# A change to a kernel

A Trainium2 kernel in raw Bass. Each change is traced through the code before it is run; then its result is given, and at the end why.

## The inputs

From the reference program:

~~~python
D_MODEL = 1024
BATCH = 1
SEQ = 256
DEPTH = 2
N_MIXERS = 2
N_GLA_LAYERS = (DEPTH + 1) // 2
N_ATTN_LAYERS = DEPTH // 2
GRID_W = 64
GLA_HEADS = 4
GLA_KEY_DIM = D_MODEL // 2
GLA_VAL_DIM = D_MODEL
GLA_DK = GLA_KEY_DIM // GLA_HEADS
GLA_DV = GLA_VAL_DIM // GLA_HEADS
GLA_GATE_RANK = 16
GLA_GATE_NORMALIZER = 16.0
GLA_CHUNK = 64
GLA_IN_DIM = 2 * GLA_KEY_DIM + 2 * GLA_VAL_DIM + 2 * GLA_GATE_RANK
ATTN_HEAD_DIM = 128
ATTN_Q_HEADS = D_MODEL // ATTN_HEAD_DIM
ATTN_KV_HEADS = 2
ATTN_GROUP = ATTN_Q_HEADS // ATTN_KV_HEADS
ATTN_QKV_DIM = (ATTN_Q_HEADS + 2 * ATTN_KV_HEADS) * ATTN_HEAD_DIM
QUERY_BLOCK = 128
ROPE_THETA = 10000.0
ROPE_PAIRS_PER_AXIS = ATTN_HEAD_DIM // 4
D_FF = 2816
CONV_WIDTH = 3
NORM_EPS = 1e-6
N_A = (DEPTH + 1) // 2
N_B = DEPTH // 2
WIDTH = 3 * D_MODEL // 2
LRU_HEADS = 12
LRU_BLOCK = WIDTH // LRU_HEADS
CONV_A = 4
CONV_B = 3
LRU_C = 8.0
_drawn_inputs = setup_inputs
def setup_inputs(seed=0):
    out = dict(first_inputs(seed))
    for name, value in second_inputs(seed + 1).items():
        if name != "x":
            out[name + "_2"] = value
    return out
def setup_inputs(seed=0):
    import zlib
    import numpy as np
    out = dict(_drawn_inputs(seed))
    spreads = {}
    factors = {'norm_mix': 3.498,
     'norm_ffn': 4.679,
     'gla_norm': 7.648,
     'attn_q_norm': 8.0,
     'attn_k_norm': 8.0,
     'ffn_b_conv': 4.774,
     'norm_g_2': 3.184,
     'a_conv_b_2': 9.587,
     'a_gate_b_2': 33.029,
     'final_g_2': 8.026}
    for name, (base, spread) in spreads.items():
        noise = np.random.default_rng([zlib.crc32(name.encode()), seed]).standard_normal(out[name].shape)
        drawn = base * np.exp(spread * noise) if base else spread * noise
        out[name] = __import__('jax').numpy.asarray(drawn.astype(out[name].dtype))
    for name, factor in factors.items():
        out[name] = (out[name] * factor).astype(out[name].dtype)
    return out
~~~

## The kernel

This version passes the check below. Parts that the changes do not touch are left out, as marked.

~~~python
import math
from contextlib import ExitStack
import numpy as np
import concourse.bass as bass
from concourse import mybir
P = 128
D = 1024
S = 256
T = S // P
KC = D // P
EPS = 1e-6
GLA_HEADS, GLA_DK, GLA_DV, GLA_RANK, CHUNK = 4, 128, 256, 16, 64
GLA_KEYS = GLA_HEADS * GLA_DK
GATE_NORM = 16.0
Q_HEADS, KV_HEADS, HD = 8, 2, 128
# ... lines 16 to 18 left out
LRU_HEADS = WIDTH // P
LRU_C = 8.0
UNIT = 2048
RAW = 3
RING = 6
FFN_ITERS = D_FF // 256
LRU_ITERS = LRU_HEADS // 2
# ... lines 26 to 28 left out
FFN_UNITS = 3 * FFN_ITERS
# ... lines 30 to 32 left out
U_LRU = U_FFN[1] + FFN_UNITS
U_SC = U_LRU + 3 * LRU_ITERS
# ... lines 35 to 38 left out
NORMS = ["mix0", "turn", "ffn0", "mix1", "ffn1", "lru", "sc"]
# ... lines 40 to 42 left out
C_LCONV = C_GB + 2 * GLA_HEADS
C_LGB = C_LCONV + 5 * LRU_HEADS
C_LAM = C_LGB + 2 * LRU_HEADS
C_SCONV = C_LAM + LRU_HEADS
N_PAR = C_SCONV + 3 * SC_ITERS
# ... lines 48 to 50 left out
    g, f, first, full = 0, 0, {}, {}
# ... lines 52 to 56 left out
        first[name], full[name] = g, f + 1
        g, f = g + banks, f + signals
    return first, full
# ... lines 60 to 70 stand in the diff
    return base + k if e == 0 else base + 3 * e - 1 + k
def ffn_unit(base, e, k):
    return up_unit(base, e, k) - (e == FFN_ITERS - 1)
MOVED = {base + FFN_UNITS - 5 + n: base + FFN_UNITS - 5 + m for base in U_FFN for n, m in ((0, 1), (1, 2), (2, 0))}
LRU_UNIT = lru_plan()
BRANCH_BANK, GATE_BANK, HEAD_BANKS = 0, 2, (1, 3)
SCORE_BANKS = [GEN["kv"] % 4, (GEN["kv"] + 1) % 4]
# ... lines 78 to 85 stand in the diff
NTH = {n: i for i, n in enumerate(NORMS)}
HALVES = 2 * T
FRONT = {n: i + 2 * (i > 0) for i, n in enumerate(NORMS)}
HI = {n: (1 + KC) * i - (KC if i else 0) for i, n in enumerate(NORMS)}
LO = KC
WARM = 29
N_CONSTS = 2
COPIES = 3
RANKS = COPIES * 2 * GLA_RANK
STEP_FFN = [0, FFN_ITERS]
STEP_LRU = 2 * FFN_ITERS
STEP_SC = STEP_LRU + LRU_ITERS + 1
SUM_FFN = [0, 2 * FFN_ITERS - 1]
SUM_SC = 2 * (2 * FFN_ITERS - 1)
RMS = {"mix0": 0, "gla": 2, "k": 4, "q": 5}
ROOTS = ["ffn0", "mix1", "ffn1", "lru", "sc", "final"]
SUMS = {"mix0": 0, "gla": 4, "ffn0": 6, "mix1": 10, "ffn1": 14, "lru": 18, "sc": 22, "final": 26}
class Chain:
    def __init__(self, eng, sem):
        self.eng, self.sem, self.n, self.per, self.i = eng, sem, 0, 0, 0
    def mark(self, ins):
        ins.then_inc(self.sem, 1)
        self.n += 1
    def wait(self):
        self.eng.wait_ge(self.sem, self.n + self.per * self.i)
# ... lines 111 to 115 left out
def two_block_kernel(nc, x_in, stream, par_in, row_in, wr_in, gup_in, gatew_in, rope_in, out):
# ... lines 117 to 119 left out
    with ctx:
        def sem(name):
            return ctx.enter_context(nc.semaphore(name))
# ... lines 123 to 129 left out
        raw = put("raw", [P, RAW, UNIT])
        w_hi = put("w_hi", [P, RING, UNIT], f32r)
        w_lo = put("w_lo", [P, RING, UNIT], f32r)
# ... lines 133 to 135 left out
        par = put("par", [P, N_PAR])
# ... lines 137 to 147 left out
        stat, mean, rstd = (put(n, [P, 20]) for n in ("stat", "mean", "rstd"))
        sp4, sp8, lam_e, lam_s, lam_q, lam_p = (put(n, [P, LRU_HEADS]) for n in ("sp4", "sp8", "lam_e", "lam_s", "lam_q", "lam_p"))
        xn_at = top
        xn = put("xn", [P, T, D])
        a_hi = put("a_hi", [P, 2, 2, S], f32r)
        a_lo = put("a_lo", [P, 2, 2, S], f32r)
# ... lines 154 to 185 left out
        xc, gg, rg, ig, ug, iu = stage(stage_at, gatew_at, *((n, [P, 2, S]) for n in ("xc", "gg", "rg", "ig", "ug", "iu")))
        xb, sgate, su, aa = stage(xn_at, xn_at + 4 * T * D, *((n, [P, 2, S]) for n in ("xb", "sgate", "su", "aa")))
        yy, actl = ig, iu
        pp, ct, sgs, ys, acts = stage(stage_at, gatew_at, *((n, [P, S]) for n in ("pp", "ct", "sgs", "ys", "acts")))
        ring = ctx.enter_context(nc.psum_tensor("ring", [P, 4, 512], f32))
        acc = ctx.enter_context(nc.psum_tensor("acc", [P, T, D], f32))
# ... lines 192 to 194 left out
        bank_done = sem("bank_done")
# ... lines 196 to 198 left out
        raw_loaded = [sem(f"raw_loaded{s}") for s in range(RAW)]
        hi_split = sem("hi_split")
        lo_split = sem("lo_split")
        used = sem("used")
        filled = sem("filled")
        ring_free = sem("ring_free")
        acc_free = [sem(f"acc_free{t}") for t in range(T)]
# ... lines 206 to 214 stand in the diff
        h_lo_ready = sem("h_lo_ready")
        heads_hi_ready = sem("heads_hi_ready")
        made = sem("made")
# ... lines 218 to 223 left out
        gate_ready = sem("gate_ready")
        act_ready = sem("act_ready")
        a_hi_ready, a_lo_ready = sem("a_hi_ready"), sem("a_lo_ready")
# ... lines 227 to 238 left out
        ri_ready, tanh_ready, decay_ready, sqrt_ready = (sem(n) for n in ("ri_ready", "tanh_ready", "decay_ready", "sqrt_ready"))
# ... lines 240 to 242 left out
        branch_free = sem("branch_free")
        conv_ready = sem("conv_ready")
        gate_free = sem("gate_free")
# ... lines 246 to 249 left out
        def turned_at(name, t, kc, n=1):
# ... lines 251 to 269 left out
        def _(sp):
# ... lines 271 to 293 left out
            for base in U_FFN:
                end = base + FFN_UNITS - 5
# ... lines 296 to 377 left out
        def _(act):
            own = Chain(act, act_own)
            def split(u, i=0, half=False):
                n = UNIT // 2 if half else UNIT
                act.wait_ge(raw_loaded[u % RAW], 16 * (u // RAW + 1) + 16 * (RING // RAW) * i)
                if u >= RING:
                    act.wait_ge(used, u - RING + 1 + RING * i)
                nc.scalar.activation(w_hi[:, u % RING, 0:n], raw[:, u % RAW, 0:n], ACT.Copy).then_inc(hi_split, 1)
# ... lines 386 to 388 left out
            def sums(t, name, halves=(0, 1)):
                for half in halves:
                    if name != "mix0":
                        act.wait_ge(*((half_added, T * LAYERS.index(name) + t + 1), (acc_free[t], FREED[name]))[half])
                    at = slice(half * 512, (half + 1) * 512)
                    squared_x = rtmp[:, at] if (name, t) == ("ffn1", 0) else xn[:, t, at]
                    nc.scalar.activation(squared_x, x[:, t, at], ACT.Square, scale=D ** -0.5,
                                         accum_out=stat[:, 2 * t + half:2 * t + half + 1]).then_inc(sumsq, 1)
            def rooted(name, t):
                n = T * ROOTS.index(name) + t
                act.wait_ge(half_ready, n + 1)
                act.wait_ge(sumsq, SUMS[name] + 2 * t + 2)
                nc.scalar.activation(root[:, n:n + 1], stat[:, 2 * t + 1:2 * t + 2], ACT.Sqrt, bias=half_mean[:, t:t + 1]).then_inc(root_ready, 1)
            def root_table(name):
                n = T * len(ROOTS) + ROOTS.index(name)
                nc.scalar.activation(root[:, n:n + 1], ident[:, 0:1], ACT.Sqrt)
            def high(name, t, kc):
                c = C_GAMMA[name] + kc
                return nc.scalar.activation(h_hi[:, kc, t * P:(t + 1) * P], turned_at(name, t, kc), ACT.Copy, scale=par[:, c:c + 1])
            def turned0(name):
                act.wait_ge(x_turned, HALVES * NTH[name] + 2)
                for kc in range(4, KC):
                    last = high(name, 0, kc)
                last.then_inc(h_hi_ready, 1)
            def turned1(name):
                for kc in range(KC):
                    if kc % 4 == 0:
                        act.wait_ge(x_turned, HALVES * NTH[name] + 3 + kc // 4)
                    high(name, 1, kc).then_inc(h_hi_ready, 1)
            def early_boundary(name, u):
                sums(0, name)
                rooted(name, 0)
                sums(1, name, (0,))
                turned0(name)
# ... lines 423 to 438 stand in the diff
                sums(t, "mix0")
            act.wait_ge(consts_loaded, 16 * N_CONSTS)
            nc.scalar.activation(copies(wr_hi), wr[:, :, :].unsqueeze(2).to_broadcast([P, KC, COPIES, 2 * GLA_RANK]),
                                 ACT.Copy).then_inc(wr_hi_ready, 1)
# ... lines 443 to 447 left out
            nc.scalar.activation(lam_e[:, :], lam_p[:, :], ACT.Exp, scale=-1.0).then_inc(lam_ready, 1)
            split(2)
            act.wait_ge(gup_loaded, 16 * COPIES)
            nc.scalar.activation(gup[:, :, :], gup_raw[:, :, :], ACT.Copy).then_inc(gup_hi_ready, 1)
# ... lines 452 to 557 left out
            def squares(t, half):
# ... lines 559 to 567 left out
                at = slice(half * 512, (half + 1) * 512)
                nc.scalar.activation(squared(t)[:, at], acc[:, t, at], ACT.Square).then_inc(sq_ready, 1)
            def exps2(n):
# ... lines 571 to 575 left out
                for k in range(2):
                    h = 2 * j + k
                    nc.scalar.activation(pm[:, n % 2, k, :], ring[:, SCORE_BANKS[n % 2], k * S:(k + 1) * S], ACT.Exp,
                                         bias=nb[:, n % 2, k:k + 1], scale=rstd[:, Q_HEADS * t + h:Q_HEADS * t + h + 1],
# ... lines 580 to 639 left out
            def branch_taken(j):
                act.wait_ge(used, LRU_UNIT["x", j] + 1)
                if j == 0:
                    nc.scalar.activation(xb[:, :, :], ring[:, 0:2, S:2 * S], ACT.Copy).then_inc(branch_crossed, 1)
                else:
                    act.wait_ge(conv_ready, j)
                    nc.scalar.activation(xb[:, :, :], ring[:, BRANCH_BANK, :].rearrange("p (k s) -> p k s", k=2),
                                         ACT.Copy).then_inc(branch_free, 1)
            def gates(e):
                for k in range(2):
                    act.wait_ge(filled, FULL["lru"] + 2 * e + k)
                    for r, buf in ((0, rg), (1, ig)):
                        c = C_LGB + 2 * (2 * e + k) + r
# ... lines 653 to 669 stand in the diff
                    act.wait_ge(sp4_ready, 1)
                for k in range(2):
                    h = 2 * e + k
                    nc.scalar.activation(ug[:, k, :], rg[:, k, :], ACT.Tanh, scale=sp4[:, h:h + 1]).then_inc(tanh_ready, 1)
            def lru_taps(j):
                if j:
                    act.wait_ge(branch_used, j)
                act.wait_ge(branch_free, j + 1)
                for k in range(2):
                    c = C_LCONV + 5 * (2 * j + k)
                    last = nc.scalar.activation(xc[:, k, :], xb[:, k, :], ACT.Identity,
                                                scale=par[:, c + 3:c + 4], bias=par[:, c + 4:c + 5])
                last.then_inc(taps_ready, 1)
            def decays(e):
# ... lines 684 to 693 stand in the diff
                    nc.scalar.activation(gg[:, :, :], ring[:, 2:4, S:2 * S], ACT.Copy).then_inc(gate_crossed, 1)
                    act.wait_ge(gate_summed, 1)
                    gate = gg[:, :, :]
                else:
                    act.wait_ge(gate_free, j)
                    gate = ring[:, GATE_BANK, :].rearrange("p (k s) -> p k s", k=2)
                nc.scalar.activation(sgate[:, :, :], gate, ACT.Sigmoid).then_inc(gate_ready, 1)
            def act_high(e):
                act.wait_ge(act_ready, STEP_LRU + e + 1)
                act.wait_ge(used, LRU_UNIT["d", e - 2] + 1 if e >= 2 else U_LRU)
                nc.scalar.activation(a_hi[:, e % 2, :, :], actl[:, :, :], ACT.Copy).then_inc(a_hi_ready, 1)
            for j in range(LRU_ITERS):
                e, plan = j - 1, LRU_AHEAD[j]
                branch_taken(j)
                if j:
# ... lines 709 to 746 stand in the diff
                crossed(up_unit(U_SC, e, 0) + 1 + 6 * i, 0)
                if splits and not first:
                    split(U_SC + 5 + 3 * e, i, half=sc_half(U_SC + 5 + 3 * e))
                act.wait_ge(pp_ready, e + 1 + 2 * i)
                nc.scalar.activation(ct[:, :], pp[:, :], ACT.Identity, scale=par[:, bass.ds(c + 2, 1)], bias=0.0).then_inc(taps_ready, 1)
# ... lines 752 to 757 left out
                else:
                    act.wait_ge(used, up_unit(U_SC, e, 1) + 1)
                    gate = ring[:, 2, S:2 * S]
                nc.scalar.activation(sgs[:, :], gate, ACT.Silu).then_inc(gate_ready, 1)
                act.wait_ge(act_ready, STEP_SC + e + 1 + 2 * i)
# ... lines 763 to 778 left out
        def _(dve):
            own = Chain(dve, dve_own)
            def split(u, i=0, half=False):
                n = UNIT // 2 if half else UNIT
# ... lines 783 to 803 stand in the diff
                        inverted(name, t)
                else:
                    dve.wait_ge(rms_ready, RMS[name] + t + 1)
                at = slice(half * 512, (half + 1) * 512)
                nc.vector.tensor_scalar(xn[:, t, at], x[:, t, at], rstd[:, t:t + 1], None, ALU.mult).then_inc(xn_ready, 1)
            def front(name, t=0, b=0):
                c = C_GAMMA[name] + 4 * b
                dve.wait_ge(x_turned, HALVES * NTH[name] + 2 * t + b + 1)
                nc.vector.tensor_tensor(h_hi[:, 4 * b:4 * b + 4, t * P:(t + 1) * P],
                                        turned_at(name, t, 4 * b, 4).rearrange("p (k s) -> p k s", k=4),
                                        par[:, c:c + 4].unsqueeze(2).to_broadcast([P, 4, P]), ALU.mult).then_inc(h_front, 1)
# ... lines 815 to 827 left out
            def low_of(name, t, b):
                if (t, b) == (0, 0):
                    dve.wait_ge(h_front, FRONT[name] + 1)
                else:
                    dve.wait_ge(h_hi_ready, HI[name] + 1 + (4 * b + 4 if t else 0))
                for kc in range(4 * b, 4 * b + 4):
                    c = C_GAMMA[name] + kc
                    part = slice(t * P, (t + 1) * P)
                    last = nc.vector.scalar_tensor_tensor(out=h_lo[:, kc, part], in0=turned_at(name, t, kc), scalar=par[:, c:c + 1],
                                                          in1=h_hi[:, kc, part].bitcast(f32), op0=ALU.mult, op1=ALU.subtract)
                    if kc % 2 == 1:
                        last.then_inc(h_lo_ready, 1)
            def residual(layer, units, t, halves=(0, 1)):
                for half in halves:
                    if (t, half) != (T - 1, 1):
                        dve.wait_ge(bank_done, (2 * T - 1) * (layer - 1) + 2 * t + half + 1)
                    else:
                        dve.wait_ge(used, units)
# ... lines 846 to 863 stand in the diff
                for half in range(2):
                    normed(name, 0, half)
                residual(layer, units, 1, (0,))
                front(name)
                low_of(name, 0, 0)
                residual(layer, units, 1, (1,))
                low_of(name, 0, 1)
                for half in range(2):
                    normed(name, 1, half)
# ... lines 873 to 879 stand in the diff
                                        ALU.add).then_inc(summed, 1)
            def two(bank):
# ... lines 882 to 893 left out
            nc.vector.tensor_tensor(copies(wr_lo), wr[:, :, :].unsqueeze(2).to_broadcast([P, KC, COPIES, 2 * GLA_RANK]),
                                    copies(wr_hi).bitcast(f32), ALU.subtract).then_inc(wr_lo_ready, 1)
# ... lines 896 to 956 left out
            for d in range(2):
# ... lines 958 to 962 left out
                for h in range(GLA_HEADS):
                    order = slice(None) if d == 0 else slice(S - 1, None, -1)
# ... lines 965 to 967 left out
            def differences(h):
                for d in range(2):
                    by_chunk = la[:, d, h, :].rearrange("p (c n) -> p c n", n=CHUNK)
                    end = by_chunk[:, :, CHUNK - 1:CHUNK] if d == 0 else by_chunk[:, :, 0:1]
# ... lines 972 to 1014 left out
            for t in range(T):
                dve.wait_ge(rms_ready, RMS["gla"] + t + 1)
                for h in range(GLA_HEADS):
                    at = slice(h * GLA_DV, (h + 1) * GLA_DV)
# ... lines 1019 to 1134 left out
            for t in range(T):
                scale = rstd[:, 16 + t * KV_HEADS:16 + (t + 1) * KV_HEADS].unsqueeze(2).to_broadcast([P, KV_HEADS, HD])
# ... lines 1137 to 1260 left out
            def scanned(e, k):
                own.mark(nc.vector.tensor_tensor_scan(out=yy[:, k, :], data0=aa[:, k, :], data1=iu[:, k, :], initial=0.0,
                                                      op0=ALU.mult, op1=ALU.add))
            def decayed(e):
                dve.wait_ge(branch_used, e + 1)
                dve.wait_ge(decay_ready, 2 * e + 2)
                own.mark(nc.vector.scalar_tensor_tensor(out=iu[:, :, :], in0=aa[:, :, :], scalar=1.0, in1=iu[:, :, :],
                                                        op0=ALU.add, op1=ALU.mult))
                own.wait()
            def recurrence(e):
                decayed(e)
                dve.wait_ge(sqrt_ready, e + 1)
                own.mark(nc.vector.tensor_tensor(iu[:, :, :], su[:, :, :], iu[:, :, :], ALU.mult))
                own.wait()
# ... lines 1275 to 1280 stand in the diff
                if j == 0:
                    dve.wait_ge(gate_crossed, 1)
                    nc.vector.tensor_tensor(gg[:, :, :], ring[:, 2:4, 0:S], gg[:, :, :], ALU.add).then_inc(gate_summed, 1)
                    dve.wait_ge(gate_summed, 1)
                    gate = gg[:, :, :]
                else:
                    dve.wait_ge(act_ready, STEP_LRU + j)
                    gate = two(GATE_BANK)
                dve.wait_ge(gate_ready, STEP_LRU + j + 1)
                nc.vector.tensor_tensor(gg[:, :, :], gate, sgate[:, :, :], ALU.mult).then_inc(gate_free, 1)
            def act_low(e):
                dve.wait_ge(a_hi_ready, STEP_LRU + e + 1)
                nc.vector.tensor_tensor(a_lo[:, e % 2, :, :], actl[:, :, :], a_hi[:, e % 2, :, :].bitcast(f32),
                                        ALU.subtract).then_inc(a_lo_ready, 1)
            for j in range(LRU_ITERS):
                e, plan = j - 1, LRU_AHEAD[j]
# ... lines 1297 to 1341 stand in the diff
                dve.wait_ge(summed, SUM_SC + 2 * e + 1 + 4 * i)
                nc.vector.tensor_tensor(pp[:, :], usum[:, 0, 0, :], usum[:, 0, 1, :], ALU.mult).then_inc(pp_ready, 1)
                if splits:
                    split(U_SC + 4 + 3 * e, i, half=sc_half(U_SC + 4 + 3 * e))
                dve.wait_ge(taps_ready, 2 * STEP_LRU + LRU_ITERS + e + 1 + 2 * i)
# ... lines 1347 to 1349 left out
                own.mark(nc.vector.scalar_tensor_tensor(out=ct[:, 2:S], in0=pp[:, 0:S - 2], scalar=par[:, bass.ds(c, 1)],
                                                        in1=ct[:, 2:S], op0=ALU.mult, op1=ALU.add))
                if splits:
                    summing(SUM_SC + 2 * e + 2 + 4 * i, 1)
                    dve.wait_ge(summed, SUM_SC + 2 * e + 2 + 4 * i)
                    branch = usum[:, 1, 0, :]
                else:
                    dve.wait_ge(gate_ready, STEP_SC + e)
                    branch = ring[:, 2, 0:S]
                own.wait()
                own.mark(nc.vector.tensor_tensor(ys[:, :], branch, ct[:, :], ALU.mult))
                dve.wait_ge(gate_ready, STEP_SC + e + 2 * i)
                own.wait()
                nc.vector.tensor_tensor(acts[:, :], ys[:, :], sgs[:, :], ALU.mult).then_inc(act_ready, 1)
                if splits:
                    split(U_SC + 5 + 3 * e, i, half=sc_half(U_SC + 5 + 3 * e))
                dve.wait_ge(a_hi_ready, STEP_SC + e + 1 + 2 * i)
                nc.vector.tensor_tensor(a_lo[:, e % 2, 0, :], acts[:, :], a_hi[:, e % 2, 0, :].bitcast(f32),
                                        ALU.subtract).then_inc(a_lo_ready, 1)
# ... lines 1369 to 1382 left out
            for t in range(T):
                inverted("final", t)
                nc.vector.scalar_tensor_tensor(out=xn[:, t, :], in0=x[:, t, :], scalar=rstd[:, t:t + 1],
                                               in1=row[:, R_FINAL:R_FINAL + D], op0=ALU.mult, op1=ALU.mult).then_inc(out_ready, 1)
        @block.tensor
        def _(pe):
            PARTS = ((0, 0), (0, 1), (1, 0))
            h_parts, w_parts, a_parts = (h_hi, h_lo), (w_hi, w_lo), (a_hi, a_lo)
            def ready(u, i=0):
                pe.wait_ge(lo_split, u + 1 + RING * i)
# ... lines 1393 to 1410 stand in the diff
            def has_high(name, t, kc):
                if t == 1 and name == "mix0":
                    if kc % 4 == 0:
# ... lines 1414 to 1420 left out
            def has_low(name, kc):
                pe.wait_ge(h_lo_ready, LO * NTH[name] + kc + 1)
            def has_low_of(name, t, kc):
                if kc % 2 == 0:
                    pe.wait_ge(h_lo_ready, LO * NTH[name] + 4 * t + kc // 2 + 1)
            def merged(u, k, i=0, done=None):
# ... lines 1427 to 1429 left out
                for f in range(2):
                    for kc in range(KC):
                        lo = kc * 256 + f * P
                        nc.tensor.matmul(ring[:, 2 * k + f, :], w_hi[:, u % RING, lo:lo + P], hh[:, kc, :, :],
                                         start=kc == 0, stop=False, skip_group_check=True)
                    for kc in range(KC):
                        lo = kc * 256 + f * P
# ... lines 1437 to 1443 stand in the diff
                        both = ring[:, 2 * k + f, :].rearrange("p (c s) -> p c s", c=2)[:, :, t * P:(t + 1) * P]
                        last = nc.tensor.matmul(both, w_hi[:, (u + k) % RING, lo:lo + P], hh[:, kc, :, t * P:(t + 1) * P],
                                                start=first, stop=end, skip_group_check=True)
                    return last
                for b in range(2):
# ... lines 1449 to 1455 stand in the diff
                            high_weights(k, kc, 0, first=kc == 0)
                for k in range(2):
                    ready(u + k)
                    for kc in range(KC):
# ... lines 1460 to 1467 left out
                    last.then_inc(used, 1)
            def wide(u, b, i=0, g=None, free=None):
                ready(u, i)
                if free is not None:
                    pe.wait_ge(*free)
                if g is not None:
                    bank(g, i)
                slot = u % RING
                for f in range(2):
                    for kc in range(KC):
                        for n, (a, c) in enumerate(PARTS):
                            lo = kc * 256 + f * P
                            last = nc.tensor.matmul(ring[:, b, f * S:(f + 1) * S], w_parts[a][:, slot, lo:lo + P],
                                                    h_parts[c][:, kc, :], start=kc == 0 and n == 0,
                                                    stop=kc == KC - 1 and n == 2, skip_group_check=True)
                last.then_inc(used, 1)
            def tall(u, lhs, kcs, first, end, i=0, layer_ends=False, tiles=range(T), halves=(0, 1)):
                ready(u, i)
                slot = u % RING
                for t in tiles:
                    for half in halves:
                        for j, kc in enumerate(kcs):
                            for n, (a, c) in enumerate(PARTS):
                                last = nc.tensor.matmul(acc[:, t, half * 512:(half + 1) * 512], lhs(a, kc, t),
                                                        w_parts[c][:, slot, j * D + half * 512:j * D + (half + 1) * 512],
                                                        start=first and j == 0 and n == 0,
                                                        stop=end and j == len(kcs) - 1 and n == 2, skip_group_check=True)
                        if layer_ends and (t, half) != (T - 1, 1):
# ... lines 1496 to 1523 stand in the diff
                for n in range(4):
                    tall(u0 + n, of_h, (2 * n, 2 * n + 1), first=n == 0, end=n == 3)
# ... lines 1526 to 1539 left out
            def product(u, b, a, c):
                for kc in range(KC):
                    if (u, c) == (U_Q, 1):
                        has_low("mix0", kc)
                    for f in range(2):
                        lo = kc * 256 + f * P
                        last = nc.tensor.matmul(ring[:, b, f * S:(f + 1) * S], w_parts[a][:, u % RING, lo:lo + P], h_parts[c][:, kc, :],
                                                start=(kc, f, a, c) == (0, 0, 0, 0), stop=(kc, a) == (KC - 1, 1), skip_group_check=True)
                return last
# ... lines 1549 to 1600 left out
            for t in range(T):
                for h in range(GLA_HEADS):
                    if (t, h) == (0, 0):
                        pe.wait_ge(ring_free, GEN["att"] + 2 * GLA_HEADS)
                    at = slice(h * GLA_DV, (h + 1) * GLA_DV)
                    far = (1 - t) * P
                    nc.tensor.matmul(o_of(t, h), qT[:, h, t * P:(t + 1) * P], v[:, t, at], start=True, stop=False,
                                     skip_group_check=True)
# ... lines 1609 to 1624 left out
            def ffn(n, after):
# ... lines 1626 to 1632 left out
                def down(e, u, i=0, end=False, tiles=range(T), halves=(0, 1)):
                    pe.wait_ge(a_lo_ready, J + e + 1 + 2 * i)
                    tall(u, lambda a, kc, t: a_parts[a][:, e % 2, kc, t * P:(t + 1) * P], (0, 1), (e, i) == (0, 0), end, i,
                         layer_ends=end, tiles=tiles, halves=halves)
# ... lines 1637 to 1815 left out
            def gates(e):
                pe.wait_ge(conv_ready, e + 1)
                if e:
                    pe.wait_ge(ri_ready, 2 * e)
                else:
                    pe.wait_ge(gate_summed, 1)
                for k in range(2):
                    for r in range(2):
                        last = nc.tensor.matmul(ring[:, HEAD_BANKS[k], r * S:(r + 1) * S],
# ... lines 1825 to 1844 stand in the diff
                        wide(up_unit(U_SC, e, k), 2, free=(summed, SUM_SC + 2 * e))
                    else:
                        merged(up_unit(U_SC, e, k), k, i, done=SUM_SC + 2 * e + k - 1 + 4 * i)
# ... lines 1848 to 1855 stand in the diff
                for e in (2, 3):
                    sc_up(e, i)
                    sc_down(e - 1, U_SC + 3 * e + 1, i)
# ... lines 1859 to 1867 left out
def tiles(a, n=P):
    return np.asarray(a).reshape(-1, n).T
def weight_stream(w):
    tile = lambda first, m: list(range(first + m * P, first + (m + 1) * P))
    units = []
    gla = w["gla_w_in"][0]
    for first in (0, GLA_KEYS):
        for n in range(2):
            units.append(wide_unit(gla, list(range(first + 256 * n, first + 256 * (n + 1)))))
    for first in (2 * GLA_KEYS, 2 * GLA_KEYS + D):
# ... lines 1878 to 1893 left out
    lru_in, lru_down = w["a_w_in_2"][0], tall_units(w["a_w_out_2"][0], 256)
    lru = {}
# ... lines 1896 to 1959 left out
~~~

## The check

Each version is built for the chip and then run in the instruction-level simulator with its race detector on. The run must end, and the outputs must be finite and agree with the reference within bounds. A version can fail by a data race, a semaphore race, a deadlock, NaN or inf, wrong values, a read of memory that it has not written, or a refusal by the build. The simulator fills memory that was never written with NaN and refuses most reads of bytes that still belong to an earlier tile.

## Change 1, to the kernel above

~~~diff
--- before.py
+++ after.py
@@ -60,11 +60,13 @@
 GEN, FULL = generations()
 def lru_plan():
     units, u = {}, U_LRU
-    for j in range(LRU_ITERS + 2):
-        for kind, e in (("x", j), ("g", j), ("d", j - 2)):
-            if 0 <= e < LRU_ITERS:
-                units[kind, e] = u
-                u += 1
+    order = [("x", 0), ("g", 0), ("x", 1)]
+    for j in range(1, LRU_ITERS + 2):
+        order += [("x", j + 1), ("g", j), ("d", j - 2)]
+    for kind, e in order:
+        if 0 <= e < LRU_ITERS:
+            units[kind, e] = u
+            u += 1
     assert u == U_SC
     return units
 def up_unit(base, e, k):
@@ -78,8 +80,8 @@
 TURNED_BANKS = [(GEN["kv"] + 2) % 4, (GEN["kv"] + 3) % 4]
 PAIRS = Q_HEADS // 2
 STEPS = T * PAIRS
-LRU_AHEAD = [([5], [6], [7]), ([8], [9], []), ([10], [11], [12]), ([13], [14], [15]), ([16], [17], [18]),
-             ([], [], []), ([], [], [19])]
+LRU_AHEAD = [([5], [6], []), ([7], [8], []), ([9], [10], []), ([11], [12], [13]), ([14], [15], [16]),
+             ([17], [18], [19])]
 LRU_AHEAD = [[[U_LRU + u for u in units] for units in step] for step in LRU_AHEAD]
 FREED = {"ffn0": 1, "mix1": 2, "ao": 3, "ffn1": 4, "lru": 5, "sc": 6, "final": 7}
 LAYERS = ["ffn0", "mix1", "ffn1", "lru", "sc", "final"]
@@ -206,9 +208,8 @@
         sumsq = sem("sumsq")
         head_sumsq = sem("head_sumsq")
         rms_ready = sem("rms_ready")
-        half_ready, root_ready, inverse_ready = sem("half_ready"), sem("root_ready"), sem("inverse_ready")
+        half_ready, root_ready = sem("half_ready"), sem("root_ready")
         xn_ready = sem("xn_ready")
-        xn_front = sem("xn_front")
         x_turned = sem("x_turned")
         h_front = sem("h_front")
         h_hi_ready = sem("h_hi_ready")
@@ -423,16 +424,6 @@
                 sums(1, name, (1,))
                 rooted(name, 1)
                 split(u)
-                turned1(name)
-            def late_boundary(name):
-                sums(0, name)
-                rooted(name, 0)
-                sums(1, name, (0,))
-                act.wait_ge(inverse_ready, 1)
-                nc.scalar.activation(xn[:, 0, 512:D], x[:, 0, 512:D], ACT.Copy, scale=rstd[:, 0:1]).then_inc(xn_front, 1)
-                sums(1, name, (1,))
-                rooted(name, 1)
-                turned0(name)
                 turned1(name)
             for t in range(T):
                 act.wait_ge(x_loaded[t], 16)
@@ -653,17 +644,6 @@
                         last = nc.scalar.activation(buf[:, k, :], ring[:, HEAD_BANKS[k], r * S:(r + 1) * S],
                                                     ACT.Sigmoid, bias=par[:, c:c + 1])
                         own.mark(last) if r == 0 else last.then_inc(ri_ready, 1)
-            def last_gates(e):
-                act.wait_ge(decay_ready, 2 * e)
-                for r, buf in ((0, rg), (1, ig)):
-                    if r:
-                        act.wait_ge(act_ready, STEP_LRU + e)
-                    for k in range(2):
-                        act.wait_ge(filled, FULL["lru"] + 2 * e + k)
-                        c = C_LGB + 2 * (2 * e + k) + r
-                        last = nc.scalar.activation(buf[:, k, :], ring[:, HEAD_BANKS[k], r * S:(r + 1) * S],
-                                                    ACT.Sigmoid, bias=par[:, c:c + 1])
-                        own.mark(last) if r == 0 else last.then_inc(ri_ready, 1)
             def tanhs(e):
                 own.wait()
                 if e == 0:
@@ -684,10 +664,9 @@
                 for k in range(2):
                     h = 2 * e + k
                     nc.scalar.activation(aa[:, k, :], rg[:, k, :], ACT.Exp, scale=sp8[:, h:h + 1]).then_inc(decay_ready, 1)
-            def roots(e, parts=(slice(0, 2),)):
+            def roots(e):
                 act.wait_ge(tanh_ready, 2 * e + 2)
-                for k in parts:
-                    nc.scalar.activation(su[:, k, :], ug[:, k, :], ACT.Sqrt).then_inc(sqrt_ready, 1)
+                nc.scalar.activation(su[:, :, :], ug[:, :, :], ACT.Sqrt).then_inc(sqrt_ready, 1)
             def gated(j):
                 act.wait_ge(used, LRU_UNIT["g", j] + 1)
                 if j == 0:
@@ -709,38 +688,31 @@
                     gates(e)
                     tanhs(e)
                 lru_taps(j)
+                if j == 0:
+                    gated(0)
+                for u in plan[0]:
+                    split(u)
+                if j > 1:
+                    gated(e)
                 if j:
                     decays(e)
                     roots(e)
-                if j < 2:
-                    gated(j)
-                for u in plan[0]:
-                    split(u)
-                if j >= 2:
-                    gated(j)
                 for u in plan[1]:
                     split(u)
-                if j == LRU_ITERS - 1:
-                    last_gates(j)
-                elif j:
+                if j:
                     act_high(e)
                 for u in plan[2]:
                     split(u)
             e = LRU_ITERS - 1
+            gates(e)
             tanhs(e)
             decays(e)
-            roots(e, (0, 1))
-            for plan in LRU_AHEAD[LRU_ITERS]:
-                for u in plan:
-                    split(u)
-            for k in range(2):
-                act.wait_ge(act_ready, STEP_LRU + e + k + 1)
-                if k == 0:
-                    act.wait_ge(used, LRU_UNIT["d", e - 2] + 1)
-                nc.scalar.activation(a_hi[:, e % 2, k, :], actl[:, k, :], ACT.Copy).then_inc(a_hi_ready, 1)
-            late_boundary("sc")
-            for u in range(U_SC + 2, U_SC + 4):
-                split(u)
+            roots(e)
+            gated(e)
+            act_high(e)
+            split(U_SC + 2)
+            root_table("sc")
+            early_boundary("sc", U_SC + 3)
             split(U_SC + 4, half=True)
             def sc_step(e, i=0, splits=3, first=False):
                 c = C_SCONV + 3 * e + 6 * i
@@ -783,21 +755,12 @@
                 dve.wait_ge(hi_split, u + 1 + RING * i)
                 nc.vector.tensor_tensor(w_lo[:, u % RING, 0:n], raw[:, u % RAW, 0:n], w_hi[:, u % RING, 0:n].bitcast(f32),
                                         ALU.subtract).then_inc(lo_split, 1)
-            def split_half(u, half):
-                at = slice(half * UNIT // 2, (half + 1) * UNIT // 2)
-                dve.wait_ge(hi_split, u + 1)
-                last = nc.vector.tensor_tensor(w_lo[:, u % RING, at], raw[:, u % RAW, at], w_hi[:, u % RING, at].bitcast(f32), ALU.subtract)
-                own.mark(last) if half == 0 else last.then_inc(lo_split, 1)
             def inverted(name, t):
                 n = T * ROOTS.index(name) + t
                 dve.wait_ge(root_ready, n + 1)
                 last = nc.vector.reciprocal(rstd[:, t:t + 1], root[:, n:n + 1])
-                if (name, t) == ("sc", 0):
-                    last.then_inc(inverse_ready, 1)
-                    dve.wait_ge(inverse_ready, 1)
-                else:
-                    own.mark(last)
-                    own.wait()
+                own.mark(last)
+                own.wait()
             def normed(name, t, half):
                 if name in ROOTS:
                     if half == 0:
@@ -846,18 +809,6 @@
                     at = slice(half * 512, (half + 1) * 512)
                     nc.vector.tensor_tensor(x[:, t, at], acc[:, t, at], x[:, t, at], ALU.add).then_inc(
                         (half_added, acc_free[t])[half], 1)
-            def late_boundary(layer, units, name):
-                residual(layer, units, 0)
-                residual(layer, units, 1, (0,))
-                normed(name, 0, 0)
-                residual(layer, units, 1, (1,))
-                front(name)
-                low_of(name, 0, 0)
-                for half in range(2):
-                    normed(name, 1, half)
-                low_of(name, 0, 1)
-                for b in range(2):
-                    low_of(name, 1, b)
             def early_boundary(layer, units, name):
                 residual(layer, units, 0)
                 split(units + 2)
@@ -873,7 +824,8 @@
                 split(units + 3)
                 for b in range(2):
                     low_of(name, 1, b)
-                split(units + 4)
+                if name != "sc":
+                    split(units + 4)
             def summing(units, k):
                 dve.wait_ge(cross_ready, units)
                 nc.vector.tensor_tensor(usum[:, k, :, :], ring[:, 2 * k:2 * k + 2, 0:S], usum[:, k, :, :],
@@ -1275,6 +1227,8 @@
                 for k in range(2):
                     scanned(e, k)
                 own.wait()
+                if e == LRU_ITERS - 1:
+                    lru_gate(e)
                 dve.wait_ge(gate_free, e + 1)
                 nc.vector.tensor_tensor(actl[:, :, :], yy[:, :, :], gg[:, :, :], ALU.mult).then_inc(act_ready, 1)
             def lru_gate(j):
@@ -1297,45 +1251,25 @@
                 if j:
                     inputs_gated(e)
                 lru_conv(j)
+                if j == 0:
+                    lru_gate(0)
+                for u in plan[0]:
+                    split(u)
+                if j > 1:
+                    lru_gate(e)
                 if j:
                     recurrence(e)
-                if j < 2:
-                    lru_gate(j)
-                for u in plan[0]:
-                    split(u)
-                if j == LRU_ITERS - 1:
-                    dve.wait_ge(act_ready, STEP_LRU + j)
-                    dve.wait_ge(used, LRU_UNIT["d", e - 2] + 1)
-                    nc.vector.tensor_copy(a_hi[:, e % 2, :, :], actl[:, :, :]).then_inc(a_hi_ready, 1)
-                    act_low(e)
-                if j >= 2:
-                    lru_gate(j)
                 for u in plan[1]:
                     split(u)
-                if 0 < j < LRU_ITERS - 1:
+                if j:
                     act_low(e)
                 for u in plan[2]:
                     split(u)
             e = LRU_ITERS - 1
             inputs_gated(e)
-            decayed(e)
-            for k in range(2):
-                dve.wait_ge(sqrt_ready, e + k + 1)
-                own.mark(nc.vector.tensor_tensor(iu[:, k, :], su[:, k, :], iu[:, k, :], ALU.mult))
-                own.wait()
-                scanned(e, k)
-                own.wait()
-                dve.wait_ge(gate_free, e + 1)
-                nc.vector.tensor_tensor(actl[:, k, :], yy[:, k, :], gg[:, k, :], ALU.mult).then_inc(act_ready, 1)
-            for k in range(2):
-                dve.wait_ge(a_hi_ready, STEP_LRU + e + k + 1)
-                nc.vector.tensor_tensor(a_lo[:, e % 2, k, :], actl[:, k, :], a_hi[:, e % 2, k, :].bitcast(f32),
-                                        ALU.subtract).then_inc(a_lo_ready, 1)
-            split_half(U_SC + 1, 0)
-            late_boundary(5, U_SC, "sc")
-            split_half(U_SC + 1, 1)
-            for u in range(U_SC + 2, U_SC + 4):
-                split(u)
+            recurrence(e)
+            act_low(e)
+            early_boundary(5, U_SC, "sc")
             def sc_step(e, i=0, splits=3):
                 c = C_SCONV + 3 * e + 6 * i
                 summing(SUM_SC + 2 * e + 1 + 4 * i, 0)
@@ -1393,18 +1327,10 @@
             def bank(g, i=0):
                 if g >= 4:
                     pe.wait_ge(ring_free, g - 3 + 4 * i)
-            def xn_at_turn(name):
-                split_here = ("sc",)
-                passed = sum(NTH[n] < NTH[name] for n in split_here)
-                return HALVES * NTH[name] - passed, passed + 1 if name in split_here else 0
             def turn(name, t):
                 for kc in range(KC):
                     if kc % 4 == 0:
-                        ready_before, by_act = xn_at_turn(name)
-                        if by_act and (t, kc) == (0, 4):
-                            pe.wait_ge(xn_front, by_act)
-                        else:
-                            pe.wait_ge(xn_ready, ready_before + 2 * t + kc // 4 + (0 if by_act and t else 1))
+                        pe.wait_ge(xn_ready, HALVES * NTH[name] + 2 * t + kc // 4 + 1)
                     last = nc.tensor.transpose(turned_at(name, t, kc), xn[:, t, kc * P:(kc + 1) * P], ident[:, :])
                     if kc % 4 == 3:
                         last.then_inc(x_turned, 1)
@@ -1437,7 +1363,7 @@
                         last = nc.tensor.matmul(ring[:, 2 * k + f, 0:S], w_lo[:, u % RING, lo:lo + P], h_hi[:, kc, :],
                                                 start=False, stop=kc == KC - 1, skip_group_check=True)
                 last.then_inc(used, 1)
-            def first_pair(name, u, turn_at=(1, KC - 2)):
+            def first_pair(name, u):
                 def high_weights(k, kc, t, first=False, end=False):
                     for f in range(2):
                         lo = kc * 256 + f * P
@@ -1449,7 +1375,7 @@
                     for k in range(2):
                         pe.wait_ge(hi_split, u + k + 1)
                         for kc in range(4 * b, 4 * b + 4):
-                            if (k, kc) == turn_at:
+                            if (k, kc) == (1, KC - 2):
                                 turn(name, 1)
                             has_high(name, 0, kc)
                             has_low_of(name, 0, kc)
@@ -1496,28 +1422,6 @@
                             last.then_inc(bank_done, 1)
                 if T - 1 in tiles and 1 in halves:
                     last.then_inc(used, 1)
-            def last_tall(u, slot, high):
-                ready(u)
-                def product(t, half, kc, a, c):
-                    return nc.tensor.matmul(acc[:, t, half * 512:(half + 1) * 512], a_parts[a][:, slot, kc, t * P:(t + 1) * P],
-                                            w_parts[c][:, u % RING, kc * D + half * 512:kc * D + (half + 1) * 512],
-                                            start=False, stop=(kc, a) == (1, 1), skip_group_check=True)
-                for kc in range(2):
-                    pe.wait_ge(a_hi_ready, high + kc + 1)
-                    for half in range(2):
-                        for c in range(2):
-                            product(0, half, kc, 0, c)
-                for t in range(T):
-                    for half in range(2):
-                        for kc in range(2):
-                            if t:
-                                for c in range(2):
-                                    product(t, half, kc, 0, c)
-                            pe.wait_ge(a_lo_ready, high + kc + 1)
-                            last = product(t, half, kc, 1, 0)
-                        if (t, half) != (T - 1, 1):
-                            last.then_inc(bank_done, 1)
-                last.then_inc(used, 1)
             def of_h(a, kc, t):
                 return h_parts[a][:, kc, t * P:(t + 1) * P]
             def project(u0):
@@ -1825,20 +1729,26 @@
                                                 gatew[:, 2 * e + k, r * P:(r + 1) * P], xc[:, k, :],
                                                 start=True, stop=True, skip_group_check=True)
                     last.then_inc(filled, 1)
-            for j in range(LRU_ITERS + 2):
-                if 1 <= j < LRU_ITERS:
-                    wide(LRU_UNIT["x", j], BRANCH_BANK, free=(branch_free, j))
-                    gates(j - 1)
+            def lru_down(e, tiles=range(T), halves=(0, 1)):
+                pe.wait_ge(a_lo_ready, STEP_LRU + e + 1)
+                end = e == LRU_ITERS - 1
+                tall(LRU_UNIT["d", e], lambda a, kc, t: a_parts[a][:, e % 2, kc, t * P:(t + 1) * P], (0, 1), first=e == 0, end=end,
+                     layer_ends=end, tiles=tiles, halves=halves)
+            for j in range(LRU_ITERS):
+                if j + 1 < LRU_ITERS:
+                    wide(LRU_UNIT["x", j + 1], BRANCH_BANK, free=(branch_free, j + 1))
+                gates(j)
+                if j:
                     wide(LRU_UNIT["g", j], GATE_BANK, free=(gate_free, j))
-                if j == LRU_ITERS - 1:
-                    gates(j)
                 if j >= 2:
-                    e = j - 2
-                    if e < LRU_ITERS - 1:
-                        pe.wait_ge(a_lo_ready, STEP_LRU + e + 1)
-                        tall(LRU_UNIT["d", e], lambda a, kc, t: a_parts[a][:, e % 2, kc, t * P:(t + 1) * P], (0, 1), first=e == 0, end=False)
-                    else:
-                        last_tall(LRU_UNIT["d", e], e % 2, STEP_LRU + e)
+                    lru_down(j - 2)
+            e = LRU_ITERS - 1
+            lru_down(e - 1, tiles=(0,))
+            lru_down(e, tiles=(0,))
+            lru_down(e - 1, tiles=(1,))
+            lru_down(e, tiles=(1,), halves=(0,))
+            turn("sc", 0)
+            lru_down(e, tiles=(1,), halves=(1,))
             def sc_up(e, i=0):
                 for k in range(2):
                     if (e, k) == (SC_ITERS - 1, 1):
@@ -1848,8 +1758,7 @@
             def sc_down(e, u, i=0, end=False):
                 pe.wait_ge(a_lo_ready, STEP_SC + e + 1 + 2 * i)
                 tall(u, lambda a, kc, t: a_parts[a][:, e % 2, 0, t * P:(t + 1) * P], (0,), (e, i) == (0, 0), end, i, layer_ends=end)
-            turn("sc", 0)
-            first_pair("sc", U_SC, turn_at=(0, 4))
+            first_pair("sc", U_SC)
             sc_up(1)
             sc_down(0, U_SC + 4)
             with pe.Fori(0, (SC_ITERS - 4) // 2) as i:
~~~

### Trace

1. Hunks in diff order.
 - `lru_plan`: reorders the 18 LRU weight units.
 - `LRU_AHEAD`: six steps instead of seven.
 - Semaphores: `inverse_ready` and `xn_front` go.
 - ACT: `late_boundary` and `last_gates` go, `roots` loses `parts`, and the j loop and tail are reordered with `gated(e)` one trip late. The tail uses one `act_high(e)`, `root_table("sc")` and `early_boundary`.
 - DVE: `split_half`, `late_boundary`, the per-k tail and the DVE-made `a_hi` go. `recurrence` calls `lru_gate(5)`, and the last `split(units + 4)` is skipped for "sc".
 - PE: `xn_at_turn`, `turn_at` and `last_tall` go. `lru_down` comes in, with `turn("sc", 0)` between pieces of the last unit.

2. Unit order. LRU_ITERS = 6, since there are 12 heads. Relative numbers: x0=0, g0=1, x1=2, x2=3, g1=4, x3=5, g2=6, d0=7, x4=8, g3=9, d1=10, x5=11, g4=12, d2=13, g5=14, d3=15, d4=16, d5=17. The total of 18 meets the assert. PE's loop issues x1; x2, g1; x3, g2, d0; x4, g3, d1; x5, g4, d2; g5, d3; then d4 and d5. `used` therefore rises in unit order: d4's increment comes with `tiles=(1,)`, before d5's. The host packing of the stream is left out.

3. Can the splits stall? `split(u)` needs unit u-6 used.
 - Trip 0: splits 5 and 6; 6 needs x0, already waited for by `branch_taken(0)`.
 - Trip 1: 7 needs g0 and 8 needs x1; `branch_taken(1)` waited for x1.
 - Trip 3: 11 needs x3, 12 needs g2 after `gated(2)`, 13 needs d0 after `act_high(2)`.
 - Trip 5: 17 needs x5, 18 needs g4, 19 needs d2.
 - Tail: 20 needs g5, 21 needs d3, 22 needs d4.
 DVE splits the same numbers in the same order, so `hi_split` and `lo_split` stay aligned. No stall here.

4. Gate calls. ACT runs `gated(0)` in trip 0, none in trip 1, `gated(1)` to `gated(4)` in trips 2 to 5, and `gated(5)` in the tail: six increments of `gate_ready`. DVE matches, with `lru_gate(5)` inside `recurrence(5)`. `lru_gate(1)` waits `act_ready >= STEP_LRU + 1`, which `recurrence(0)` gives in trip 1. `g2` waits `gate_free >= 2`, given by `lru_gate(1)`. Bank 2 is thus read before it is rewritten, and the head banks 1 and 3 are guarded by `ri_ready`.

5. Does an alias break? `yy` is `ig` and `actl` is `iu`. `gates(e+1)` on ACT rewrites `ig` after `act_high(e)`, which waited for the product that read `yy`. For e=5, `gates(5)` follows `act_high(4)`. `aa`, `su` and `sgate` overlay `xn`. ACT's Square writes wait for `half_added`, which DVE issues after its waits on the last scan and on `gate_free >= 6`. These are closed.

6. Boundary to "sc". `lru_down(5, tiles=(0,))` increments `bank_done` twice, and tile 1 half 0 a third time, then comes `turn("sc", 0)`. DVE's `residual(5, U_SC, 0)` and `normed` supply `xn_ready`; NTH is 6, so the first wait is 25. `residual(.., 1, (0,))` needs only the third `bank_done`. `residual(.., 1, (1,))` needs `used >= U_SC`, which follows the turn on PE. There is no cycle. PE writing `acc[:, 1, 512:1024]` while DVE reads `acc[:, 1, 0:512]` is two different 2 KiB banks; the Trainium skill's PSUM page raises a collision only for one bank and quadrant. The ring banks of the LRU loop are drained by then, because `xn_ready` follows `lru_gate(5)`.

7. Counts of `act_ready` across LRU. Before: `recurrence(0..4)` gave 5 and the per-k tail gave 2, so 7 in all. That is the `+ 1` in `STEP_SC = STEP_LRU + LRU_ITERS + 1`. After: `recurrence(0..5)` gives one each through `nc.vector.tensor_tensor(actl[:, :, :], ...).then_inc(act_ready, 1)`, so 6. Is `STEP_SC` altered? No hunk of the diff touches that line.

8. Counts of `a_hi_ready` and `a_lo_ready`. Before, `a_hi_ready`: four from `act_high(0..3)`, one from DVE's `tensor_copy`, two from the tail, 7 in all; `a_lo_ready` likewise 5 + 2 = 7. After: `act_high(0..5)` and `act_low(0..5)` give 6 each. `gate_ready` had six before and after; DVE's `wait_ge(gate_ready, STEP_SC + e + 2 * i)` at e=0 asks STEP_LRU + 7, met by the first Silu. That confirms the reading of the constant: the gate wait lacks a `+ 1` because `STEP_SC` carries it.

9. First short-conv step, e=0, i=0. DVE forms `acts` with `.then_inc(act_ready, 1)`, bringing the count to STEP_LRU + 7. ACT, in `sc_step(0)`, runs `act.wait_ge(act_ready, STEP_SC + e + 1 + 2 * i)`, which is STEP_LRU + 8. DVE next reaches `dve.wait_ge(a_hi_ready, STEP_SC + e + 1 + 2 * i)`, STEP_LRU + 8, with the count at STEP_LRU + 6. Only ACT's part behind its own wait could raise it, so both engines stand still. PE's `sc_down(0, U_SC + 4)` needs `a_lo_ready >= STEP_LRU + 8` and stands too.

10. Can an unseen increment fill the gap? The old printed increments already summed to exactly the 7 the waits demanded, and the new ones are one fewer on each of three semaphores. The left-out lines are unchanged, so an extra there would have shifted the passing version as well.

11. Weighing. The LRU loop, the aliases, the banks and the boundary close on printed waits. The stale `STEP_SC` leaves ACT, DVE and PE one short on every schedule, at the first short-conv step, before any output is written. The forecast is a hang there.

Verdict before the run: it deadlocks (chance of passing: 4 in 100).

### Result

The version deadlocked.

~~~text
DeadlockException: Deadlock detected!
simulate(): machine quiescent with 9 timeline(s) still parked — deadlock:
  Core 0: DVE waits for ACT, ACT waits for DVE.
  The program has branches, so an instruction said to be still to come may never run.
  Core 0: DVE is stuck at I-3195 (TensorTensor, kernel.py:1301): a_hi_ready (Sem147) is 28 and must be >= 30. ACT I-1560 (Activation, kernel.py:736) would add 1, but comes 1 instruction after I-1559, where ACT is stuck; 5 more instructions would add to it.
  Core 0: ACT is stuck at I-1559 (EventSemaphore, just before kernel.py:736): act_ready (Sem146) is 29 and must be >= 30. DVE I-3254 (TensorTensor, kernel.py:1297) would add 1, but comes 21 instructions after I-3195, where DVE is stuck; 4 more instructions would add to it.
  Core 0: PL is stuck at I-396 (TensorScalarPtr, kernel.py:339): sumsq (Sem122) is 26 and must be >= 27. ACT I-1711 (Activation, kernel.py:396) would add 1, but comes 76 instructions after I-1559, where ACT is stuck; 3 more instructions would add to it.
  Core 0: PE is stuck at I-7266 (EventSemaphore, just before kernel.py:1417): a_lo_ready (Sem148) is 28 and must be >= 30. DVE I-3195 (TensorTensor, kernel.py:1301) would add 1, but DVE is stuck at it; 5 more instructions would add to it.
  Core 0: SP is stuck at I-7704 (FusedRegOps, just before kernel.py:275): lo_split 
~~~

## Trying a fix

Steps 7 to 9 found it: `STEP_SC` counts seven LRU products, the new loop makes six. The message's 28 is STEP_LRU + 6 and its 30 is STEP_SC + 1. The constant must drop by one; both `gate_ready` waits on DVE, written without `+ 1`, must then gain it.

~~~diff
--- before.py
+++ after.py
@@ -97,5 +97,5 @@
 STEP_FFN = [0, FFN_ITERS]
 STEP_LRU = 2 * FFN_ITERS
-STEP_SC = STEP_LRU + LRU_ITERS + 1
+STEP_SC = STEP_LRU + LRU_ITERS
 SUM_FFN = [0, 2 * FFN_ITERS - 1]
 SUM_SC = 2 * (2 * FFN_ITERS - 1)
@@ -1289,9 +1289,9 @@
                     branch = usum[:, 1, 0, :]
                 else:
-                    dve.wait_ge(gate_ready, STEP_SC + e)
+                    dve.wait_ge(gate_ready, STEP_SC + e + 1)
                     branch = ring[:, 2, 0:S]
                 own.wait()
                 own.mark(nc.vector.tensor_tensor(ys[:, :], branch, ct[:, :], ALU.mult))
-                dve.wait_ge(gate_ready, STEP_SC + e + 2 * i)
+                dve.wait_ge(gate_ready, STEP_SC + e + 1 + 2 * i)
                 own.wait()
                 nc.vector.tensor_tensor(acts[:, :], ys[:, :], sgs[:, :], ALU.mult).then_inc(act_ready, 1)
~~~

With STEP_SC at 28, the first short-conv step asks 29 of `act_ready`, `a_hi_ready` and `a_lo_ready`, which that step itself supplies. Both gate waits keep their old numbers, so each still covers the Silu of its own step. The risk is a left-out use of `STEP_SC` that relied on 29, or a race or wrong value in the reordered LRU loop that the hang hid. The printed aliases and banks close, so a pass is likely. Chance of passing: 82 in 100.

The patched version passed the check.

The run confirms the recount: the three waits of the first short-conv step are now met, and the rest of the kernel, reordered LRU loop included, passes the check; the patched version was not run on a chip. The patch cures the fault. Both gate thresholds keep their numbers and the three other waits ask one less, so it adds no order and gives up no part of the change. No run tested the two `+ 1` lines without the new constant.

## Why change 1 failed

The deciding rule, from the code and the message, is that a `wait_ge` never ends when it asks for more than its semaphore can reach while that wait still stands; the increments that the message lists as still to come lie at or behind the stuck waits. Before the change the last LRU step worked per k, and its extra increment on each of the three semaphores matched the constant's `+ 1`. A chip would hang at the same waits by that arithmetic; not run.

The trace in hindsight. The trace's forecast of a hang was right. Steps 7 to 9 decided it, and they hold. Step 2 leaves the host packing open; the patched version, which shares it, shows no failure there.

To carry over. When a change alters how often a semaphore is incremented, as by merging or splitting the increments of a loop's last step, recount its total against the base constant that later waits use. Where one constant serves several semaphores, check also those whose total did not change.
